# A change to a kernel

A Trainium2 kernel in raw Bass for eight cores. Each change is traced through the code before it is run; then its result is given, and at the end why.

## The inputs

From the reference program:

~~~python
D_MODEL = 2048
BATCH = 1
SEQ = 16384
DEPTH = 1
MIX_WIDTH = D_MODEL
CONV_WIDTH = D_MODEL // 2
ATTN_WIDTH = MIX_WIDTH - CONV_WIDTH
HEAD_DIM = 64
N_HEADS = ATTN_WIDTH // HEAD_DIM
N_KV_HEADS = 2
GQA_GROUP = N_HEADS // N_KV_HEADS
KV_WIDTH = N_KV_HEADS * HEAD_DIM
CONV_KERNEL = 31
WINDOW = 128
BLOCK = 128
ROPE_THETA = 500000.0
ROTARY_DIM = HEAD_DIM // 4
RMS_EPS = 1e-6
LN_EPS = 1e-5
NEG_INF = -1e30
SPLIT_SIZES = (ATTN_WIDTH, KV_WIDTH, KV_WIDTH, ATTN_WIDTH,
               CONV_WIDTH, CONV_WIDTH, CONV_WIDTH)
IN_COLS = sum(SPLIT_SIZES)
SPLIT_POINTS = tuple(int(v) for v in np.cumsum(SPLIT_SIZES)[:-1])
kernel_name = "hymba_conformer_swa_sink_hybrid"
def setup_inputs(seed: int = 0) -> dict:
    key = jax.random.key(seed)
    ks = jax.random.split(key, 16)
    f32 = jnp.float32
    x = jax.random.normal(ks[0], (BATCH, SEQ, D_MODEL), f32)
    positions = jnp.broadcast_to(jnp.arange(SEQ, dtype=jnp.int32), (BATCH, SEQ))
    pre_norm_g = 1.0 + 0.05 * jax.random.normal(ks[1], (DEPTH, D_MODEL), f32)
    w_in = jax.random.normal(ks[2], (DEPTH, D_MODEL, IN_COLS), f32) * D_MODEL ** -0.5
    b_in = 0.02 * jax.random.normal(ks[3], (DEPTH, IN_COLS), f32)
    sinks = jax.random.normal(ks[4], (DEPTH, N_HEADS), f32)
    w_dw = jax.random.normal(ks[5], (DEPTH, CONV_KERNEL, CONV_WIDTH), f32) * CONV_KERNEL ** -0.5
    b_dw = 0.02 * jax.random.normal(ks[6], (DEPTH, CONV_WIDTH), f32)
    conv_ln_g = 1.0 + 0.05 * jax.random.normal(ks[7], (DEPTH, CONV_WIDTH), f32)
    conv_ln_b = 0.02 * jax.random.normal(ks[8], (DEPTH, CONV_WIDTH), f32)
    w_pw = jax.random.normal(ks[9], (DEPTH, CONV_WIDTH, CONV_WIDTH), f32) * CONV_WIDTH ** -0.5
    b_pw = 0.02 * jax.random.normal(ks[10], (DEPTH, CONV_WIDTH), f32)
    w_out = jax.random.normal(ks[11], (DEPTH, MIX_WIDTH, D_MODEL), f32) * MIX_WIDTH ** -0.5
    b_out = 0.02 * jax.random.normal(ks[12], (DEPTH, D_MODEL), f32)
    post_norm_g = 1.0 + 0.05 * jax.random.normal(ks[13], (DEPTH, D_MODEL), f32)
    return {"x": x, "positions": positions, "pre_norm_g": pre_norm_g, "w_in": w_in, "b_in": b_in,
            "sinks": sinks, "w_dw": w_dw, "b_dw": b_dw, "conv_ln_g": conv_ln_g, "conv_ln_b": conv_ln_b,
            "w_pw": w_pw, "b_pw": b_pw, "w_out": w_out, "b_out": b_out, "post_norm_g": post_norm_g}
~~~

## The kernel

This version passes the check below. Parts that the changes do not touch are left out, as marked.

~~~python
import contextlib
import numpy as np
import concourse.bass as bass
import concourse.mybir as mybir
from concourse.bass_utils import run_bass_kernel_spmd
F32 = mybir.dt.float32
BF16 = mybir.dt.bfloat16
I32 = mybir.dt.int32
U8 = mybir.dt.uint8
U16 = mybir.dt.uint16
ALU = mybir.AluOpType
AF = mybir.ActivationFunctionType
SELF_SYNC = {'pe': False, 'act': True, 'dve': True, 'pool': True, 'sp': False}
# ... lines 14 to 30 left out
        self.waits = []
        self.marked = False
        self.dma = None
        self.rank = 0
        self.kn = None
class Ctx:
    ENGS = ('pe', 'act', 'dve', 'pool', 'sp')
# ... lines 38 to 57 left out
    def dsem(self, name):
        s = self.stack.enter_context(self.nc.semaphore("ds_" + name))
        d = _DSem(s, name)
        self.dsems.append(d)
        return d
# ... lines 63 to 65 left out
    def _flat(L):
        out = []
        for t in L:
            if isinstance(t, T):
                out.append(t)
# ... lines 71 to 73 left out
    def _emit(self, E, fn, R, W, dma=None, nowait=False, group=False):
        R = self._flat(R)
        W = self._flat(W)
        deps = []
        if not nowait:
            for t in R:
                if t.w is not None:
                    deps.append(t.w)
            for t in W:
                if t.w is not None:
                    deps.append(t.w)
# ... lines 85 to 88 left out
        for d in deps:
            if d[0] == 'eng':
                _, Fe, seq = d
# ... lines 92 to 97 left out
                op.waits.append(d)
# ... lines 99 to 102 left out
            else:
                _, ds, val = d
# ... lines 105 to 110 left out
                op.waits.append(d)
# ... lines 112 to 114 left out
        self.ops[E].append(op)
# ... lines 116 to 129 left out
    def op(self, E, fn, R=(), W=()):
        return self._emit(E, fn, R, W)
    def dma(self, E, out, in_, ds, R=(), W=(), nowait=False, group=False, **kw):
        return self._emit(E, lambda e: e.dma_start(out=out, in_=in_, **kw), R, W, dma=ds, nowait=nowait, group=group)
    def finish(self, out_sems):
        nc = self.nc
        op = _Op('sp', None, len(self.ops['sp']))
        for ds in out_sems:
            op.waits.append(('dma', ds, ds.count))
        self.ops['sp'].append(op)
# ... lines 140 to 173 left out
        with nc.Block() as block:
            block.tensor(replay('pe'))
            block.scalar(replay('act'))
            block.vector(replay('dve'))
            block.gpsimd(replay('pool'))
            block.sync(replay('sp'))
D = 2048
SEQ = 16384
NCORES = 8
TPC = SEQ // NCORES
HALO = 128
SUP = 1024
NSUP = TPC // SUP
NJ = SUP // 128
NTIL = TPC // 128 + 1
INC = 5376
RMS_EPS = 1e-6
LN_EPS = 1e-5
PI = float(np.pi)
BLK = 512
HW = 32 + SUP
C_BGLUV = 0
C_BGLUG = 8
C_BGC = 16
C_BGA = 24
C_BDW = 32
C_LNG = 40
C_LNB = 48
C_BPW = 56
C_SINK = 64
C_FLAG = 80
C_INVF = 81
C_ID = 89
NCA = C_ID + 128
C_MCUR = NCA
C_MPREV = C_MCUR + 128
C_MSEL = C_MPREV + 128
C_MADD = C_MSEL + 128
C_WDW = C_MADD + 128
C_EYE4 = C_WDW + 8 * 32
NCP = C_EYE4 + 32
class Buf:
    __slots__ = ("ap", "ts", "off", "nbytes")
    def __init__(self, ap, ts, off, nbytes):
        self.ap = ap
        self.ts = ts
        self.off = off
        self.nbytes = nbytes
# ... lines 222 to 234 stand in the diff
    nc = bass.Bass("TRN2", target_bir_lowering=False)
    x_ext = nc.dram_tensor("x_ext", [TPC + HALO, D], F32, kind="ExternalInput").ap()
    pos_t = nc.dram_tensor("pos_t", [128, NTIL], I32, kind="ExternalInput").ap()
    w_in = nc.dram_tensor("w_in", [128, 16 * INC], F32, kind="ExternalInput").ap()
    w_out = nc.dram_tensor("w_out", [128, 16 * D], F32, kind="ExternalInput").ap()
    w_pw = nc.dram_tensor("w_pw", [128, 8 * 1024], F32, kind="ExternalInput").ap()
    cpack_d = nc.dram_tensor("cpack", [128, NCP], F32, kind="ExternalInput").ap()
    gpre_d = nc.dram_tensor("gpre_bc", [128, D], F32, kind="ExternalInput").ap()
    gpost_d = nc.dram_tensor("gpost_bc", [128, D], F32, kind="ExternalInput").ap()
    bout_d = nc.dram_tensor("bout_bc", [128, D], F32, kind="ExternalInput").ap()
    bqkv_d = nc.dram_tensor("bqkv_bc", [128, 1280], F32, kind="ExternalInput").ap()
    out_d = nc.dram_tensor("out", [TPC, D], F32, kind="ExternalOutput").ap()
    def wv(src, col0, ncols, k0=0, nk=16, kt=16):
        return src[:, col0 * kt + k0 * ncols:col0 * kt + (k0 + nk) * ncols].rearrange("p (k n) -> p k n", n=ncols)
    cx = Ctx(nc)
    with cx:
        O_XT = 9216
        O_MIX = O_XT + 36864
        O_WB = O_MIX + 32768
        O_Y = O_WB + 32768
        O_Z = O_Y + 32768
        O_KV = O_Z + 16384
        O_CV = O_KV + 7168
        O_AT = O_CV + 17920
        ARENA = O_AT + 26624
        arena = cx.sb("arena", [128, ARENA], U8)
        BT = [T(f"blk{i}") for i in range(ARENA // BLK)]
        def mk(off, shape, dt):
            n = int(np.prod(shape))
            nb = n * _esz(dt)
            assert off % 4 == 0 and off + nb <= ARENA, (off, nb)
            ap = arena[:, off:off + nb].bitcast(dt)
            if len(shape) == 2:
                ap = ap.rearrange("p (a b) -> p a b", b=shape[1])
            elif len(shape) == 3:
                ap = ap.rearrange("p (a b c) -> p a b c", b=shape[1], c=shape[2])
            elif len(shape) == 4:
                ap = ap.rearrange("p (a b c d) -> p a b c d", b=shape[1], c=shape[2], d=shape[3])
            return Buf(ap, BT[off // BLK:(off + nb - 1) // BLK + 1], off, nb)
        class Bump:
            def __init__(self, start, end):
                self.p = start
                self.end = end
            def __call__(self, shape, dt, align=BLK):
                self.p = (self.p + align - 1) // align * align
                b = mk(self.p, shape, dt)
                self.p += b.nbytes
                assert self.p <= self.end, (self.p, self.end)
                return b
        bp = Bump(0, O_XT)
        def own(shape, dt, name):
            b_ = bp(shape, dt, align=32)
            return Buf(b_.ap, [T(name)], b_.off, b_.nbytes)
# ... lines 288 to 290 left out
        idn = own([128], BF16, "idn")
        nsink = own([16], F32, "nsink")
        bgh = own([8], F32, "bgh")
        ones_f = own([128], F32, "ones_f")
        cs = own([NTIL, 16], F32, "cs")
        smb = [own([8], F32, "sm%d" % i) for i in range(4)]
        sml = own([16], F32, "sml")
        smp = [own([8], F32, "smp%d" % i) for i in range(4)]
        tail = own([8, 32], BF16, "tail")
        kvt = own([3, 128], BF16, "kvt")
        ast = [{n: own([8], F32, n + str(i)) for n in ("nmx", "nm", "esi", "es", "rsum", "den", "rden")} for i in range(3)]
        cpack = [cpa, cpb_]
        class _CP:
            def __getitem__(self, key):
                c = key[1]
                if c.stop <= NCA:
                    return cpa.ap[:, c]
                return cpb_.ap[:, c.start - NCA:c.stop - NCA]
        cp = _CP()
        ident_bf = idn.ap
        mcur_bf = cst_bf.ap[:, 0, :]
        mprev_bf = cst_bf.ap[:, 1, :]
        msel_u = cst_bf.ap[:, 2, :].bitcast(U16)
        psum = cx.ps("psum", [128, 4096], F32)
        bank = [psum[:, i * 512:(i + 1) * 512] for i in range(8)]
        bank_bf = [b.bitcast(BF16) for b in bank]
        BK = [T(f"bk{i}") for i in range(8)]
        rot = {"list": list(range(8)), "i": 0}
        def nbank():
            L = rot["list"]
            b = L[rot["i"] % len(L)]
            rot["i"] += 1
            return b
        s_c = cx.dsem("const")
        s_c2 = cx.dsem("const2")
        s_c3 = cx.dsem("const3")
        s_wq = [cx.dsem("wq%d" % i) for i in range(4)]
        s_gpre = cx.dsem("gpre")
        s_bqkv = cx.dsem("bqkv")
        s_bkv = cx.dsem("bkv")
        s_gpost = cx.dsem("gpost")
        s_bout = cx.dsem("bout")
        s_x = [cx.dsem("x%d" % i) for i in range(5)]
        s_wb = [cx.dsem("wb0"), cx.dsem("wb1")]
        s_kvw = cx.dsem("kvw")
        s_kvw2 = cx.dsem("kvw2")
        s_wo = [cx.dsem("wo0"), cx.dsem("wo1")]
        s_o = [cx.dsem("o%d" % i) for i in range(3)]
        s_x4 = cx.dsem("xr4")
        s_ss = [cx.dsem("ss%d" % i) for i in range(2)]
        scr = nc.dram_tensor("scr", [2, 128, HW], BF16, kind="Internal").ap()
# ... lines 342 to 347 stand in the diff
        s_w3 = [cx.dsem("w3%d" % i) for i in range(2)]
        s_oq = [cx.dsem("oq%d" % i) for i in range(4)]
        XT0 = mk(O_XT, [16, 1152], BF16)
        XT1 = mk(O_XT, [16, 1024], BF16)
        class Pair:
            def __init__(self, name):
                self.a = T(name + "a")
                self.b = T(name + "b")
                self.ts = [self.a, self.b]
        xt_t = [[Pair(f"xt{s}_{j}") for j in range(9)] for s in range(2)]
        def xcol(s, j):
            return j * 128 if s == 0 else (j - 1) * 128
        MIX = mk(O_MIX, [16, SUP], BF16)
        mix_t = [[T(f"mx{k}_{j}") for j in range(NJ)] for k in range(16)]
        mixc = [mk(O_MIX + k * 2048, [SUP], BF16) for k in range(16)]
        WQ0 = mk(O_WB, [2, 16, 256], BF16).ap
        WBUF = [mk(O_WB + i * 16384, [16, 512], BF16) for i in range(2)]
        WO = [mk(O_Y + i * 16384, [16, 512], BF16) for i in range(2)]
        kT = mk(O_KV, [2, 1152], BF16)
        kT_t = [T(f"kt{j}") for j in range(9)]
        V = mk(O_KV + 4608, [9, 2, 64], BF16)
        V_t = [T(f"v{j}") for j in range(9)]
        yT = [[mk(O_Y + c * 4096 + h * 2048, [512], F32) for h in range(2)] for c in range(8)]
        zT = [mk(O_Z + c * 2048, [SUP], BF16) for c in range(8)]
        gateA = [mk(O_Z + c * 2048, [SUP], BF16) for c in range(8)]
        rs = mk(O_CV, [4, HW], BF16)
        hglu = [mk(O_CV + 8704 + i * 2560, [HW], BF16) for i in range(2)]
        diag = [mk(O_CV + 13824 + i * 2048, [8, 4, 32], BF16) for i in range(2)]
        pos_i = mk(O_CV, [NTIL], I32)
        pos_f = mk(O_CV + 512, [NTIL], F32)
        ang = mk(O_CV + 1024, [NTIL, 8], F32)
        rr_us = [mk(O_CV + o_, [NTIL, 8], F32) for o_ in (2048, 5120)]
        rr_k = mk(O_CV + 3072, [NTIL, 8], I32)
        rr_kf = mk(O_CV + 4096, [NTIL, 8], F32)
        C1 = 6.28125
        C2 = float(2 * np.pi - 6.28125)
        def rope_tables():
            cx.op('dve', lambda e: e.tensor_copy(out=pos_f.ap, in_=pos_i.ap), R=[pos_i], W=[pos_f])
            cx.op('dve', lambda e: e.tensor_tensor(
                out=ang.ap, in0=pos_f.ap.unsqueeze(2).broadcast_to([128, NTIL, 8]),
                in1=cp[:, C_INVF:C_INVF + 8].unsqueeze(1).broadcast_to([128, NTIL, 8]), op=ALU.mult),
                R=[pos_f, cpa], W=[ang])
            for which in range(2):
                rr_u = rr_us[which]
                shift = 0.25 if which == 0 else 0.0
                lo, hi = (-1.5 * PI, 0.5 * PI) if which == 0 else (-PI, PI)
                cx.op('dve', lambda e, shift=shift, rr_u=rr_u: e.tensor_scalar(
                    out=rr_u.ap, in0=ang.ap, scalar1=float(1.0 / (2 * np.pi)), scalar2=shift,
                    op0=ALU.mult, op1=ALU.add), R=[ang], W=[rr_u])
# ... lines 397 to 434 left out
        def wload(src, col0, R=()):
# ... lines 436 to 452 left out
        def p1_load(s, j, n, bufs, R=()):
# ... lines 454 to 457 left out
            cx.dma('sp', xb.ap, x_ext[row:row + 128, :], s_x[i], R=R, W=[xb] + extra)
        def p1_sq(s, j, n, bufs, junk=None):
            xs, xns, gp = bufs
            xb = xs[n % len(xs)]
            out = junk or xns[n % len(xns)]
            sm = smp[n % 4]
            extra = xt_t[0] if s == 1 and j == 1 else []
            cx.op('act', lambda e: e.activation(out=out.ap, in_=xb.ap, func=AF.Square, accum_out=sm.ap[:, 0:1]),
                  R=[xb], W=[out, sm] + extra)
            cx.op('act', lambda e: e.activation(out=sm.ap[:, 1:2], in_=sm.ap[:, 0:1], func=AF.Sqrt, scale=1.0 / D,
                                                bias=RMS_EPS), R=[sm], W=[sm])
        def p1_n(s, j, n, bufs):
            xs, xns, gp = bufs
            xb = xs[n % len(xs)]
            xn = xns[n % len(xns)]
            sm = smp[n % 4]
            rsb = sm.ap[:, 1:2]
            cx.op('dve', lambda e: e.reciprocal(out=rsb, in_=rsb), R=[sm], W=[sm])
            cx.op('dve', lambda e: e.scalar_tensor_tensor(
                out=xn.ap, in0=xb.ap, scalar=rsb, in1=gp.ap, op0=ALU.mult, op1=ALU.mult),
                R=[xb, sm, gp], W=[xn])
            return xn
        def p1_a(s, j, n, bufs):
            p1_sq(s, j, n, bufs)
            return p1_n(s, j, n, bufs)
        def p1_b(s, j, xn):
            bA, bB = nbank(), nbank()
            for k in range(16):
                bb = bA if k < 8 else bB
                cx.op('pe', lambda e, k=k, bb=bb: e.transpose(
                    out=bank_bf[bb][:, (k % 8) * 128:(k % 8 + 1) * 128],
                    in_=xn.ap[:, k * 128:(k + 1) * 128], identity=ident_bf),
                    R=[xn, idn], W=[BK[bb]])
            xv = (XT0 if s == 0 else XT1).ap
            c0 = xcol(s, j)
            extra = xt_t[0] if s == 1 and j == 1 else []
            cx.op('act', lambda e: e.copy(
                out=xv[:, 0:8, c0:c0 + 128],
                in_=bank_bf[bA].rearrange("p (k n) -> p k n", n=128)), R=[BK[bA]], W=[xt_t[s][j].a] + extra)
            cx.op('dve', lambda e: e.tensor_copy(
                out=xv[:, 8:16, c0:c0 + 128],
                in_=bank_bf[bB].rearrange("p (k n) -> p k n", n=128)), R=[BK[bB]], W=[xt_t[s][j].b] + extra)
        out_t = [T("out%d" % i) for i in range(NSUP * NJ)]
        nxt = {}
        def superblock(s):
            row0 = s * SUP
            xv = (XT0 if s == 0 else XT1).ap
            xts = xt_t[s]
            def xh(j, k):
                return xts[j].a if k < 8 else xts[j].b
            at = Bump(O_CV, O_AT)
# ... lines 509 to 515 stand in the diff
            rk2 = [at([2, 2, 8], F32) for _ in range(2)]
            if s == 0:
                KVW = mk(O_Z, [16, 256], BF16)
                kvh = [mk(O_Z + 4096 * h, [8, 256], BF16) for h in range(2)]
                bq = mk(O_Z + 8192, [1024], F32)
                bkv = mk(O_Z + 12288, [256], F32)
            else:
                KVW = mk(O_Z, [16, 256], BF16)
                kvh = [KVW, KVW]
                bq = mk(O_XT + 32768, [1024], F32)
                bkv = at([256], F32)
            def rope(src3, dst3, H, jg, r1, r2, RS_, RD_, E='dve', P='act'):
                u = src3[:, :, 0:16].rearrange("p h (t e) -> p h t e", e=8)
                cosb = cs.ap[:, jg, 0:8].unsqueeze(1).unsqueeze(1).broadcast_to([128, H, 2, 8])
                sinb = cs.ap[:, jg, 8:16].unsqueeze(1).unsqueeze(1).broadcast_to([128, H, 2, 8])
                a1 = r1.ap[:, 0:H, :, :]
                a2 = r2.ap[:, 0:H, :, :]
                cx.op(E, lambda e: e.tensor_tensor(out=a1, in0=u, in1=cosb, op=ALU.mult), R=[cs] + RS_, W=[r1])
                cx.op(E, lambda e: e.tensor_tensor(out=a2, in0=u, in1=sinb, op=ALU.mult), R=[cs] + RS_, W=[r2])
                cx.op(E, lambda e: e.tensor_tensor(out=dst3[:, :, 0:8], in0=a1[:, :, 0, :], in1=a2[:, :, 1, :],
                                                       op=ALU.subtract), R=[r1, r2], W=RD_)
                cx.op(E, lambda e: e.tensor_tensor(out=dst3[:, :, 8:16], in0=a1[:, :, 1, :], in1=a2[:, :, 0, :],
                                                       op=ALU.add), R=[r1, r2], W=RD_)
                if P is None:
                    return
                if P == 'act':
                    cx.op('act', lambda e: e.copy(out=dst3[:, :, 16:64], in_=src3[:, :, 16:64]), R=RS_, W=RD_)
                else:
                    cx.op(P, lambda e: e.tensor_copy(out=dst3[:, :, 16:64], in_=src3[:, :, 16:64]), R=RS_, W=RD_)
            cnt = {"kv": 0, "q": 0}
            def kv_a(j):
                n = cnt["kv"]
                cnt["kv"] += 1
                kf, kb, r1, r2 = kvf[n % 3], kb2[n % 3], rk1[n % 2], rk2[n % 2]
                c0 = xcol(s, j)
                b = nbank()
                for k in range(16):
                    cx.op('pe', lambda e, k=k: e.matmul(
                        out=bank[b][:, 0:256], lhsT=xv[:, k, c0:c0 + 128], rhs=KVW.ap[:, k, :],
                        start=(k == 0), stop=(k == 15)), R=[kvh[k // 8], xh(j, k)], W=[BK[b]])
                cx.op('dve', lambda e: e.tensor_tensor(out=kf.ap, in0=bank[b][:, 0:256], in1=bkv.ap,
                                                       op=ALU.add), R=[BK[b], bkv], W=[kf])
                rope(kf.ap[:, 0:128].rearrange("p (h d) -> p h d", d=64), kb.ap[:, :, 0, :], 2, s * 8 + j, r1, r2, [kf], [kb])
                cx.op('dve', lambda e: e.tensor_copy(out=kb.ap[:, :, 1, :], in_=kb.ap[:, :, 0, :]), R=[kb], W=[kb])
                cx.op('dve', lambda e: e.tensor_copy(
                    out=V.ap[:, j, :, :], in_=kf.ap[:, 128:256].rearrange("p (h d) -> p h d", d=64)),
                    R=[kf], W=[V_t[j]])
                return kb
            def kv_b(j, kb):
                bt = nbank()
                for g in range(2):
                    cx.op('pe', lambda e, g=g: e.transpose(
                        out=bank_bf[bt][:, g * 128:(g + 1) * 128], in_=kb.ap[:, g, :, :].rearrange("p a d -> p (a d)"),
                        identity=ident_bf), R=[kb, idn], W=[BK[bt]])
                cx.op('act', lambda e: e.copy(
                    out=kT.ap[:, :, j * 128:(j + 1) * 128],
                    in_=bank_bf[bt][:, 0:256].rearrange("p (g n) -> p g n", n=128)), R=[BK[bt]], W=[kT_t[j]])
            def q_h(b, j, wp, h):
                c0 = xcol(s, j)
                for k in range(16):
                    cx.op('pe', lambda e, k=k: e.matmul(
                        out=bank[b][:, h * 256:(h + 1) * 256], lhsT=xv[:, k, c0:c0 + 128], rhs=WQ0[:, h, k, :],
                        start=(k == 0), stop=(k == 15)), R=[wp[h][k // 8], xh(j, k)], W=[BK[b]])
# ... lines 579 to 585 stand in the diff
                    for k in range(16):
                        if g == 0:
                            cx.op('pe', lambda e, k=k: e.matmul(
                                out=bank[b].rearrange("p (h n) -> p h n", h=2), lhsT=xv[:, k, c0:c0 + 128], rhs=WQ0[:, :, k, :],
                                start=(k == 0), stop=(k == 15)), R=[wq[0][k // 8], wq[1][k // 8], xh(j, k)], W=[BK[b]])
                        else:
                            cx.op('pe', lambda e, k=k: e.matmul(
                                out=bank[b], lhsT=xv[:, k, c0:c0 + 128], rhs=wq.ap[:, k, :],
                                start=(k == 0), stop=(k == 15)), R=[wq, xh(j, k)], W=[BK[b]])
                cx.op('dve', lambda e: e.tensor_tensor(
                    out=f.ap, in0=bank[b], in1=bq.ap[:, g * 512:(g + 1) * 512], op=ALU.add),
                    R=[BK[b], bq], W=[f])
# ... lines 598 to 603 stand in the diff
                    cx.op('pe', lambda e, t=t: e.transpose(
                        out=bank_bf[bt][:, t * 128:(t + 1) * 128], in_=b_.ap[:, t * 128:(t + 1) * 128],
                        identity=ident_bf), R=[b_, idn], W=[BK[bt]])
                cx.op('act', lambda e: e.copy(
                    out=MIX.ap[:, 4 * g:4 * g + 4, (j - 1) * 128:j * 128],
                    in_=bank_bf[bt][:, 0:512].rearrange("p (t n) -> p t n", n=128)),
                    R=[BK[bt]], W=[mix_t[4 * g + t][j - 1] for t in range(4)])
            lag = []
            def later(f, depth=2):
                lag.append(f)
                while len(lag) > depth - 1:
                    lag.pop(0)()
            def drain():
                while lag:
                    lag.pop(0)()
            rot["list"] = list(range(8))
            if s == 0:
                bufs = p1_bufs(0)
                gp = bufs[2]
                grow = mk(O_AT, [D], F32)
                wslot["n"] = 1
                wq0 = [[mk(O_WB + h * 8192 + q * 4096, [8, 256], BF16) for q in range(2)] for h in range(2)]
                wq0f = wq0[0] + wq0[1]
                cx.dma('sp', grow.ap[0:1, :], gpre_d[0:1, :], s_gpre, W=[grow], nowait=True)
                p1_load(0, 1, 0, bufs)
                cx.dma('sp', pos_i.ap, pos_t, s_c2, W=[pos_i], nowait=True)
                cx.dma('sp', cpa.ap, cpack_d[:, 0:NCA], s_c, W=[cpa], nowait=True)
                order = [1, 2, 3, 4, 5, 6, 7, 8, 0]
                for n in (1, 2):
                    p1_load(0, order[n], n, bufs)
                cx.dma('sp', bkv.ap, bqkv_d[:, 1024:1280], s_bkv, W=[bkv])
                p1_load(0, order[3], 3, bufs)
                for h, sem in ((0, s_kvw), (1, s_kvw2)):
                    cx.dma('pool', kvh[h].ap, wv(w_in, 1024, 256, 8 * h, 8), sem, R=[bufs[0][0]], W=[kvh[h]])
                for i in range(4):
                    cx.dma('pool', wq0f[i].ap, wv(w_in, 256 * (i // 2), 256, 8 * (i % 2), 8), s_wq[i], W=[wq0f[i]])
                p1_load(0, order[4], 4, bufs, R=[wq0f[2]])
                cx.dma('sp', bq.ap, bqkv_d[:, 0:1024], s_bqkv, W=[bq])
                onesr = mk(O_AT + 8192, [128], F32)
                cx.op('dve', lambda e: e.memset(onesr.ap, 1.0), W=[onesr])
                cx.op('act', lambda e: e.activation(out=smp[3].ap[:, 0:1], in_=onesr.ap[:, 0:1], func=AF.Sqrt),
                      R=[onesr], W=[smp[3]])
                cx.op('dve', lambda e: e.tensor_copy(out=idn.ap, in_=cp[:, C_ID:C_ID + 128]), R=[cpa], W=[idn])
                gpq = [mk(gp.off + n * 2048, [512], F32) for n in range(4)]
                for n in range(4):
                    cx.op('pe', lambda e, n=n: e.matmul(
                        out=bank[n], lhsT=onesr.ap[0:1, :], rhs=grow.ap[0:1, n * 512:(n + 1) * 512],
                        start=True, stop=True), R=[onesr, grow], W=[BK[n]])
                rope_tables()
# ... lines 653 to 656 left out
                free = [4, 5, 6, 7, 0, 1, 2, 3]
                own_b, xns, kvb, qbb = {}, {}, {}, {}
                xv0 = XT0.ap
                def f_SQ(n):
                    p1_sq(0, order[n], n, bufs, junk)
                def f_SIN(n):
                    rope_sin()
                def f_N(n):
                    xns[n] = p1_n(0, order[n], n, bufs)
                    if n + 5 < 9:
                        p1_load(0, order[n + 5], n + 5, bufs)
                    if n == 3:
                        cx.dma('sp', cpb_.ap, cpack_d[:, NCA:NCP], s_c3, W=[cpb_])
                def f_B(n):
                    bs = own_b['B', n] = [free.pop(0), free.pop(0)]
                    for k in range(16):
                        bb = bs[k // 8]
                        cx.op('pe', lambda e, k=k, bb=bb: e.transpose(
                            out=bank_bf[bb][:, (k % 8) * 128:(k % 8 + 1) * 128],
                            in_=xns[n].ap[:, k * 128:(k + 1) * 128], identity=ident_bf),
                            R=[xns[n], idn], W=[BK[bb]])
                def f_E(n, h):
                    b = own_b['B', n][h]
                    c0 = xcol(0, order[n])
                    o_ = xv0[:, 8 * h:8 * h + 8, c0:c0 + 128]
                    i_ = bank_bf[b].rearrange("p (k n) -> p k n", n=128)
                    if h == 0:
                        cx.op('act', lambda e: e.copy(out=o_, in_=i_), R=[BK[b]], W=[xts[order[n]].a])
                    else:
                        cx.op('dve', lambda e: e.tensor_copy(out=o_, in_=i_), R=[BK[b]], W=[xts[order[n]].b])
                    free.append(b)
# ... lines 688 to 691 left out
                def f_KV(n):
                    j = order[n]
                    c0 = xcol(0, j)
                    b = own_b['KV', n] = free.pop(0)
                    for k in range(16):
                        cx.op('pe', lambda e, k=k: e.matmul(
                            out=bank[b][:, 0:256], lhsT=xv0[:, k, c0:c0 + 128], rhs=KVW.ap[:, k, :],
                            start=(k == 0), stop=(k == 15)), R=[kvh[k // 8], xh(j, k)], W=[BK[b]])
                def f_K1(n):
                    b = own_b['KV', n]
                    kf, kb, r1, r2 = kvf[n % 3], kb2[n % 3], rk1[n % 2], rk2[n % 2]
                    cx.op('dve', lambda e: e.tensor_tensor(out=kf.ap, in0=bank[b][:, 0:256], in1=bkv.ap,
                                                           op=ALU.add), R=[BK[b], bkv], W=[kf])
                    free.append(b)
                    rope(kf.ap[:, 0:128].rearrange("p (h d) -> p h d", d=64), kb.ap[:, :, 0, :], 2, order[n], r1, r2,
                         [kf], [kb], 'dve', None)
                def f_K2(n):
                    kf, kb = kvf[n % 3], kb2[n % 3]
                    cx.op('act', lambda e: e.copy(
                        out=kb.ap[:, :, 0, 16:64],
                        in_=kf.ap[:, 0:128].rearrange("p (h d) -> p h d", d=64)[:, :, 16:64]), R=[kf], W=[kb])
                def f_K3(n):
                    j = order[n]
                    kf, kb = kvf[n % 3], kb2[n % 3]
                    cx.op('dve', lambda e: e.tensor_copy(out=kb.ap[:, :, 1, :], in_=kb.ap[:, :, 0, :]), R=[kb], W=[kb])
                    cx.op('dve', lambda e: e.tensor_copy(
                        out=V.ap[:, j, :, :], in_=kf.ap[:, 128:256].rearrange("p (h d) -> p h d", d=64)),
                        R=[kf], W=[V_t[j]])
                def f_KT(n):
                    kb = kb2[n % 3]
                    b = own_b['KT', n] = free.pop(0)
                    for g in range(2):
                        cx.op('pe', lambda e, g=g: e.transpose(
                            out=bank_bf[b][:, g * 128:(g + 1) * 128], in_=kb.ap[:, g, :, :].rearrange("p a d -> p (a d)"),
                            identity=ident_bf), R=[kb, idn], W=[BK[b]])
                def f_KE(n):
                    j = order[n]
                    b = own_b['KT', n]
                    cx.op('act', lambda e: e.copy(
                        out=kT.ap[:, :, j * 128:(j + 1) * 128],
                        in_=bank_bf[b][:, 0:256].rearrange("p (g n) -> p g n", n=128)), R=[BK[b]], W=[kT_t[j]])
                    free.append(b)
                def f_QA(n):
                    own_b['Q', n] = free.pop(0)
                    q_h(own_b['Q', n], order[n], wq0, 0)
                def f_QB(n):
                    q_h(own_b['Q', n], order[n], wq0, 1)
                def f_QF(n):
                    b, f = own_b['Q', n], qf[n % 2]
                    cx.op('dve', lambda e: e.tensor_tensor(out=f.ap, in0=bank[b], in1=bq.ap[:, 0:512], op=ALU.add),
# ... lines 742 to 771 stand in the diff
                        steps[name](int(n))
                play(SEQ_A)
                wq1 = wq[0]
                late_consts()
                cnt["q"] = 8
                rot["i"] = 0
            else:
                wq0, wq1 = nxt["wq"]
                for j in range(1, 9):
                    b_ = q_a(0, j, wq0)
                    later(lambda j=j, b_=b_: q_b(0, j, b_))
                cx.dma('sp', bkv.ap, bqkv_d[:, 1024:1280], s_bkv, W=[bkv])
                cx.op('act', lambda e: e.copy(out=kT.ap[:, :, 0:128], in_=kvt.ap[:, 0:2, :]), R=[kvt], W=[kT] + kT_t)
                cx.op('dve', lambda e: e.tensor_copy(out=V.ap[:, 0, :, :], in_=kvt.ap[:, 2, :].rearrange("p (g d) -> p g d", d=64)),
                      R=[kvt], W=[V] + V_t)
                for j in range(1, 9):
                    kb = kv_a(j)
                    later(lambda j=j, kb=kb: kv_b(j, kb))
            wga = [wload(w_in, 1280), None]
            for j in range(1, 9):
# ... lines 792 to 798 stand in the diff
                    b = nbank()
                    c0 = xcol(s, 1) + t2 * 512
                    for k in range(16):
                        cx.op('pe', lambda e, k=k, b=b, c0=c0, c=c: e.matmul(
                            out=bank[b], lhsT=wga[c // 4].ap[:, k, (c % 4) * 128:(c % 4 + 1) * 128],
                            rhs=xv[:, k, c0:c0 + 512], start=(k == 0), stop=(k == 15)),
                            R=[wga[c // 4]] + xts[1 + 4 * t2:5 + 4 * t2], W=[BK[b]])
                    cx.op('act', lambda e, b=b, t2=t2, c=c: e.activation(
                        out=gateA[c].ap[:, t2 * 512:(t2 + 1) * 512], in_=bank[b], func=AF.Silu,
                        bias=cp[:, C_BGA + c:C_BGA + c + 1]), R=[BK[b], cpa], W=[gateA[c]])
                    drain()
                if c == 3:
                    wgl = [wload(w_in, 2304), None, None, None]
            wgl[1] = wload(w_in, 2304 + 512)
            eb = [mk(O_AT + i * 4096, [8, 128], F32) for i in range(2)]
            pn = [mk(O_AT + 8192 + i * 2048, [8, 128], BF16) for i in range(2)]
            ptb = mk(O_AT + 12288, [8, 128], BF16)
            ptc = [mk(O_AT + o_, [8, 128], BF16) for o_ in (14336, 24576)]
            ub = [mk(O_AT + 16384 + i * 2048, [512], F32) for i in range(2)]
            vb = [mk(O_AT + 20480 + i * 2048, [512], F32) for i in range(2)]
            ysum = [mk(O_MIX + 24576 + i * 2048, [512], F32) for i in range(2)]
            qsum = [mk(O_MIX + 28672 + i * 2048, [512], F32) for i in range(2)]
            sq = [mk(O_MIX + 20480 + i * 2048, [512], F32) for i in range(2)]
            mixhi = [t for k in range(8, 16) for t in mix_t[k]]
            rot["list"] = [0, 1, 3]
            if s == 0:
                GRP = [(96, 0, 352), (448, 352, 352), (800, 704, 352)]
            else:
                GRP = [(0, 32, 352), (352, 384, 352), (704, 736, 320)]
            cnt["glu"] = 0
            cnt["y"] = 0
            def glu_group(c, gi):
                ue = 2 * c + gi // 2 if gi != 1 else None
                st, h0, n = GRP[gi]
                wbuf = wgl[c // 2]
                o = (c % 2) * 256
                hg = hglu[c % 2]
                t_lo = (st // 128) if s == 0 else 1 + st // 128
                t_hi = ((st + n - 1) // 128) if s == 0 else 1 + (st + n - 1) // 128
                RX = xts[t_lo:t_hi + 1]
                u = ub[cnt["glu"] % 2]
                v = vb[cnt["glu"] % 2]
                cnt["glu"] += 1
                bv = nbank()
                for k in range(16):
                    cx.op('pe', lambda e, k=k: e.matmul(
                        out=bank[bv][:, 0:n], lhsT=wbuf.ap[:, k, o:o + 128],
                        rhs=xv[:, k, st:st + n], start=(k == 0), stop=(k == 15)), R=[wbuf.h[k // 8]] + RX, W=[BK[bv]])
                cx.op('act', lambda e: e.activation(
# ... lines 848 to 880 left out
            def conv_store(c):
                cx.dma('sp', scr[c % 2], hglu[c % 2].ap, s_ss[c % 2], R=[hglu[c % 2]], W=[scr_t[c % 2]])
            def conv_shuffle(c):
                for i in range(4):
                    cx.dma('sp', rs.ap[32 * i:32 * (i + 1), :, 0:HW - i],
# ... lines 886 to 916 left out
            def att_s(ui):
                g, j = units[ui]
                st = ast[ui % 3]
                for t in range(4):
                    for eh in range(2):
                        b = 4 + 2 * eh + t // 2
                        cx.op('pe', lambda e, b=b, eh=eh, t=t: e.matmul(
                            out=bank[b][:, (t % 2) * 256:(t % 2) * 256 + 256],
                            lhsT=MIX.ap[64 * eh:64 * eh + 64, 4 * g + t, (j - 1) * 128:j * 128],
                            rhs=kT.ap[64 * eh:64 * eh + 64, g, (j - 1) * 128:(j + 1) * 128],
                            start=True, stop=True, tile_position=(64 * eh, 0)),
                            R=[kT_t[j - 1], kT_t[j], mix_t[4 * g + t][j - 1]], W=[BK[b]])
# ... lines 929 to 964 left out
            def att_d(ui):
                pu, pc = pn[ui % 2], ptc[ui % 2]
                cx.dma('sp', pc.ap, pu.ap.rearrange("p h k -> p (h k)"), s_pt[ui % 2], R=[pu], W=[pc], transpose=True)
# ... lines 968 to 973 left out
            def att_o(ui):
# ... lines 975 to 986 left out
                cx.op('dve', lambda e: e.tensor_tensor(
                    out=MIX.ap[:, 4 * g:4 * g + 4, (j - 1) * 128:j * 128],
                    in0=bank[OB].rearrange("p (t q) -> p t q", q=128), in1=arena_gate(g, j), op=ALU.mult),
                    R=[BK[OB]] + gateA[4 * g:4 * g + 4], W=[mix_t[4 * g + t][j - 1] for t in range(4)])
# ... lines 991 to 1005 left out
            for c in range(8):
# ... lines 1007 to 1029 left out
                if c < (NJ if s + 1 < NSUP else NJ - 1):
                    r0 = row0 + c * 128
                    cx.dma('sp', out_d[r0:r0 + 128, :], x_ext[r0 + HALO:r0 + HALO + 128, :], s_cp, W=[out_t[s * NJ + c]],
# ... lines 1033 to 1060 left out
            mean_sb = [lnb([512], F32) for _ in range(2)]
            rstd_sb = [lnb([512], F32) for _ in range(2)]
            tln = [lnb([512], F32) for _ in range(4)]
# ... lines 1064 to 1071 left out
            for t2 in range(2):
                cx.op('act', lambda e, t2=t2: e.copy(out=mean_sb[t2].ap, in_=bank[4 + t2]),
# ... lines 1074 to 1116 left out
            for c2 in range(8):
                for t2 in range(2):
# ... lines 1119 to 1125 left out
                    cx.op('dve', lambda e, b=b, c2=c2, msl=msl: e.scalar_tensor_tensor(
                        out=msl, in0=bank[b], scalar=cp[:, C_BPW + c2:C_BPW + c2 + 1], in1=msl,
                        op0=ALU.add, op1=ALU.mult),
                        R=[BK[b], mixc[8 + c2], cpa], W=[mixc[8 + c2]] + mix_t[8 + c2][4 * t2:4 * t2 + 4])
                if c2 % 4 == 3:
                    w3.append(wload_half(w_out, 1536, c2 // 4, 16, s_w3))
# ... lines 1132 to 1137 left out
            if more:
                yf.append(mk(O_AT + 16384, [D], F32))
# ... lines 1140 to 1143 left out
            cx.dma('sp', bout.ap, bout_d, s_bout, W=[bout])
            cx.dma('sp', gpost.ap, gpost_d, s_gpost, W=[gpost])
            def o_mm(j, n):
                b = nbank()
                y = yf[y_of[j]]
                for k in range(16):
                    cx.op('pe', lambda e, k=k: e.matmul(
                        out=bank[b], lhsT=MIX.ap[:, k, j * 128:(j + 1) * 128], rhs=wo[n][k][0].ap[:, wo[n][k][1], :],
                        start=(k == 0), stop=(k == 15)), R=[wo[n][k][0], mix_t[k][j]], W=[BK[b]])
# ... lines 1153 to 1155 left out
            def o_load(j):
                r_in = row0 + HALO + j * 128
                xr = xr_of[j]
                cx.dma('sp', xr.ap, x_ext[r_in:r_in + 128, :], s_x4, W=[xr])
            def o_fin(j):
# ... lines 1161 to 1165 left out
                cx.op('act', lambda e: e.activation(
                    out=MIX.ap[:, :, j * 128:(j + 1) * 128], in_=y.ap.rearrange("p (k n) -> p k n", n=128), func=AF.Square,
                    accum_out=ssb), R=[y], W=[sm] + [mix_t[k][j] for k in range(16)])
# ... lines 1169 to 1174 left out
            def o_last(j):
# ... lines 1176 to 1181 left out
                for n in range(4):
                    b = nbank()
                    for k in range(16):
                        cx.op('pe', lambda e, k=k, b=b, n=n: e.matmul(
                            out=bank[b], lhsT=MIX.ap[:, k, j * 128:(j + 1) * 128], rhs=wo[n][k][0].ap[:, wo[n][k][1], :],
                            start=(k == 0), stop=(k == 15)), R=[wo[n][k][0], mix_t[k][j]], W=[BK[b]])
# ... lines 1188 to 1201 left out
                for n in range(4):
# ... lines 1203 to 1205 left out
                    cx.dma('sp', out_d[r_out:r_out + 128, n * 512:(n + 1) * 512], zq[n].ap, s_oq[n], R=[zq[n]])
            if more:
                bufs = p1_bufs(1)
                cx.dma('sp', bufs[2].ap, gpre_d, s_gpre, R=[w2], W=[bufs[2]])
# ... lines 1210 to 1216 left out
            def p1_step(t):
                if not more or t > 8:
                    return
                p1_b(1, t, pend.pop(t))
# ... lines 1221 to 1226 left out
            def o_call(j, n):
# ... lines 1228 to 1234 left out
                if k in PB:
                    t = 1 + PB.index(k)
                    p1_step(t)
                    if t == 8:
                        cx.dma('sp', bq1.ap, bqkv_d[:, 0:1024], s_bqkv, W=[bq1])
# ... lines 1240 to 1251 left out
            if more:
# ... lines 1253 to 1264 left out
                nxt["wq"].append(wload(w_in, 512))
# ... lines 1266 to 1282 left out
def _host_inputs(x, positions, pre_norm_g, w_in, b_in, sinks, w_dw, b_dw, conv_ln_g, conv_ln_b,
# ... lines 1284 to 1295 left out
    def chunks(w, sizes):
        kt = w.shape[0] // 128
        parts, c0 = [], 0
        for n in sizes:
            parts.append(w[:, c0:c0 + n].reshape(kt, 128, n).transpose(1, 0, 2).reshape(128, kt * n))
# ... lines 1301 to 1337 left out
    for c in range(NCORES):
# ... lines 1339 to 1347 left out
        cpk = cpack.copy()
# ... lines 1349 to 1351 left out
        in_maps.append({
# ... lines 1353 to 1365 left out
~~~

## The check

Each version is built for the chip and then run in the instruction-level simulator with its race detector on. The run must end, and the outputs must be finite and agree with the reference within bounds. A version can fail by a data race, a semaphore race, a deadlock, NaN or inf, wrong values, a read of memory that it has not written, or a refusal by the build. The simulator fills memory that was never written with NaN and refuses most reads of bytes that still belong to an earlier tile.

## Change 1, to the kernel above

~~~diff
--- before.py
+++ after.py
@@ -222,13 +222,12 @@
 def _esz(dt):
     return 2 if dt in (BF16, U16) else (1 if dt == U8 else 4)
 SEQ_A = """
-SQ.0 SQ.1 N.0 N.1 B.0 SQ.2 Eb.0 B.1 Ea.0 SIN.0 N.2 Ea.1 Eb.1 B.2 Ea.2 Eb.2 SQ.3 KV.0 N.3 KV.1 KV.2
-K1.0 K1.1 K2.0 B.3 Ea.3 K1.2 QA.0 K2.1 Eb.3 K2.2 QA.1 K3.0 K3.1 K3.2 KT.0 KT.1 KE.0 KT.2 QA.2 KE.1
-KE.2 QA.3 KV.3 QB.0 K1.3 SQ.4 QB.1 QF.0 K2.3 QR.0 N.4 QB.2 QF.1 SQ.5 B.4 QT.0 QE.0 QR.1 QF.2 K3.3
-QB.3 Eb.4 Ea.4 N.5 QR.2 KT.3 QA.4 QT.1 QE.1 KE.3 SQ.6 QF.3 B.5 QT.2 QR.3 QB.4 Eb.5 Ea.5 N.6 QE.2
-QT.3 SQ.7 QA.5 QF.4 B.6 QR.4 QE.3 N.7 QB.5 Ea.6 SQ.8 QT.4 Eb.6 B.7 QF.5 QA.6 Ea.7 QR.5 Eb.7 N.8 QE.4
-QB.6 QT.5 QF.6 QE.5 B.8 QR.6 QA.7 Ea.8 Eb.8 QT.6 QE.6 QB.7 KV.4 QF.7 QR.7 KV.5 K1.4 K2.4 K3.4 QT.7
-KV.6 QE.7 K1.5 K2.5 KT.4 K3.5 KE.4 KV.7 K1.6 K2.6 KT.5 K1.7 KE.5 KV.8 K3.6 K2.7 K3.7 K1.8
+SQ.0 SQ.1 N.0 N.1 B.0 SQ.2 Eb.0 B.1 Ea.0 SIN.0 N.2 Ea.1 Eb.1 B.2 Ea.2 Eb.2 SQ.3 KV.0 N.3 KV.1 KV.2 K1.0 K1.1
+K2.0 B.3 Ea.3 K1.2 QA.0 K2.1 Eb.3 K2.2 QA.1 K3.0 K3.1 K3.2 KT.0 KT.1 KE.0 KT.2 QA.2 KE.1 KE.2 QA.3 KV.3 QB.0
+K1.3 SQ.4 QB.1 QF.0 K2.3 QR.0 QT.0 N.4 QB.2 QF.1 SQ.5 B.4 QR.1 QT.1 QF.2 K3.3 QB.3 Eb.4 Ea.4 N.5 QR.2 QT.2
+KT.3 QA.4 KE.3 SQ.6 QF.3 B.5 QR.3 QT.3 QB.4 Eb.5 Ea.5 N.6 SQ.7 QA.5 QF.4 B.6 QR.4 QT.4 N.7 QB.5 Ea.6 SQ.8 Eb.6
+B.7 QF.5 QA.6 Ea.7 QR.5 QT.5 Eb.7 N.8 QB.6 QF.6 B.8 QR.6 QT.6 QA.7 Ea.8 Eb.8 QB.7 KV.4 QF.7 QR.7 QT.7 KV.5
+K1.4 K2.4 K3.4 KV.6 K1.5 K2.5 KT.4 K3.5 KE.4 KV.7 K1.6 K2.6 KT.5 K1.7 KE.5 KV.8 K3.6 K2.7 K3.7 K1.8
 """
 SEQ_B = ("KT.6 KE.6 KT.7 KE.7 K2.8 K3.8", "KT.8 KE.8")
 def build_program():
@@ -342,6 +341,7 @@
         scr_t = [T("scr%d" % i) for i in range(2)]
         s_pt = [cx.dsem("pt%d" % i) for i in range(2)]
         s_rs = cx.dsem("rs")
+        s_qt = [cx.dsem("qt%d" % i) for i in range(4)]
         s_wh = [[cx.dsem("wh%d%d" % (i, h)) for h in range(2)] for i in range(2)]
         s_cp = cx.dsem("cp")
         s_pw = [cx.dsem("pw%d" % i) for i in range(2)]
@@ -509,7 +509,8 @@
             qf = [at([512], F32) for _ in range(2)]
             kvf = [at([256], F32) for _ in range(3)]
             kb2 = [at([2, 2, 64], BF16) for _ in range(3)]
-            qb = [at([512], BF16) for _ in range(2)]
+            NQ = 4 if s == 0 else 2
+            qb = [at([512], BF16) for _ in range(NQ)]
             rt1 = [at([8, 2, 8], F32) for _ in range(2)]
             rt2 = [at([8, 2, 8], F32) for _ in range(2)]
             rk1 = [at([2, 2, 8], F32) for _ in range(2)]
@@ -579,7 +580,7 @@
             def q_a(g, j, wq, done=None, E='dve'):
                 n = cnt["q"]
                 cnt["q"] += 1
-                f, b_, r1, r2 = qf[n % 2], qb[n % 2], rt1[n % 2], rt2[n % 2]
+                f, b_, r1, r2 = qf[n % 2], qb[n % NQ], rt1[n % 2], rt2[n % 2]
                 c0 = xcol(s, j)
                 b = nbank() if done is None else done
                 if done is None:
@@ -598,6 +599,9 @@
                 rope(f.ap.rearrange("p (h d) -> p h d", d=64), b_.ap.rearrange("p (h d) -> p h d", d=64),
                      8, s * 8 + j, r1, r2, [f], [b_], E, 'pool' if E == 'pool' else 'dve')
                 return b_
+            def q_d(g, j, b_):
+                cx.dma('sp', MIX.ap[:, 4 * g:4 * g + 4, (j - 1) * 128:j * 128], b_.ap, s_qt[j % 4], R=[b_],
+                       W=[mix_t[4 * g + t][j - 1] for t in range(4)], transpose=True)
             def q_b(g, j, b_):
                 bt = nbank()
                 for t in range(4):
@@ -742,30 +746,17 @@
                           R=[BK[b], bq], W=[f])
                     free.append(b)
                 def f_QR(n):
-                    f, b_ = qf[n % 2], qb[n % 2]
+                    f, b_ = qf[n % 2], qb[n % NQ]
                     rope(f.ap.rearrange("p (h d) -> p h d", d=64), b_.ap.rearrange("p (h d) -> p h d", d=64),
                          8, order[n], rt1[n % 2], rt2[n % 2], [f], [b_], 'pool', 'pool')
                     if n == 3:
                         wq.append(wload(w_in, 512))
                 def f_QT(n):
-                    b_ = qb[n % 2]
-                    b = own_b['QT', n] = free.pop(0)
-                    for t in range(4):
-                        cx.op('pe', lambda e, t=t: e.transpose(
-                            out=bank_bf[b][:, t * 128:(t + 1) * 128], in_=b_.ap[:, t * 128:(t + 1) * 128],
-                            identity=ident_bf), R=[b_, idn], W=[BK[b]])
-                def f_QE(n):
-                    j = order[n]
-                    b = own_b['QT', n]
-                    cx.op('act', lambda e: e.copy(
-                        out=MIX.ap[:, 0:4, (j - 1) * 128:j * 128],
-                        in_=bank_bf[b][:, 0:512].rearrange("p (t n) -> p t n", n=128)),
-                        R=[BK[b]], W=[mix_t[t][j - 1] for t in range(4)])
-                    free.append(b)
+                    q_d(0, order[n], qb[n % NQ])
                 wq = []
                 steps = {"SQ": f_SQ, "SIN": f_SIN, "N": f_N, "B": f_B, "Ea": f_Ea, "Eb": f_Eb, "KV": f_KV, "K1": f_K1,
                          "K2": f_K2, "K3": f_K3, "KT": f_KT, "KE": f_KE, "QA": f_QA, "QB": f_QB, "QF": f_QF, "QR": f_QR,
-                         "QT": f_QT, "QE": f_QE}
+                         "QT": f_QT}
                 def play(text):
                     for tok in text.split():
                         name, n = tok.split(".")
@@ -792,7 +783,10 @@
                 b_ = q_a(1, j, wq1)
                 if s == 0 and j < 3:
                     play(SEQ_B[j - 1])
-                later(lambda j=j, b_=b_: q_b(1, j, b_))
+                if s == 0:
+                    q_d(1, j, b_)
+                else:
+                    later(lambda j=j, b_=b_: q_b(1, j, b_))
             wga[1] = wload(w_in, 1792)
             for c in range(8):
                 for t2 in range(2):
~~~

### Trace

1. The diff, hunk by hunk.
 - `SEQ_A`: the `QE.n` tokens go, and each `QT.n` now follows `QR.n`. `QT.0` moves ahead of `N.4`.
 - Four new semaphores, `s_qt[0..3]`.
 - `qb` grows from 2 to `NQ = 4` buffers of 1024 B when `s == 0`; it stays at 2 for `s == 1`.
 - `q_a` indexes `qb[n % NQ]`.
 - New `q_d`: an SP DMA transpose from `b_` to `MIX[:, 4g:4g+4, (j-1)*128:j*128]` on `s_qt[j % 4]`.
 - `f_QR` uses `qb[n % NQ]`. `f_QT` becomes `q_d`, and `f_QE` with its PSUM bank is removed.
 - The g=1 loop calls `q_d` at once for s=0 and keeps the lagged `q_b` for s=1.

2. Bank list after the reorder. `free` starts with 8.
 - `B.0` leaves 6, `Eb.0` 7, `B.1` 5; after `Ea.0 Ea.1 Eb.1` it is 8. `KV.0..2` leave 5.
 - Mid-way: `KT.2 QA.2` bring it to 3, `KE.1 KE.2` to 5, `QA.3 KV.3` to 3, `K1.3` to 4, `QF.0` to 5, `QF.1` to 6, `B.4` to 4.
 - The tail: `B.8` leaves 6, `QA.7` 5, `Ea.8 Eb.8` 7, `K1.8` ends at 8.
 - The minimum is 3, so no pop from an empty list. Bank ownership is still carried by `BK[b]`.

3. Does the new order use a rotated buffer before its old reader is emitted?
 - `qf` (2 slots): `QF.2` follows `QR.0`, `QF.3` follows `QR.1`, `QF.7` follows `QR.5`.
 - `kb2`/`kvf` (3 slots): `K1.3` follows `KT.0` and `K3.0`; `K1.5` follows `KT.2`; `K1.7` follows `KT.4` and `K3.4`; `K1.8` follows `KT.5` and `K3.5`.
 - `QA.6` follows `Ea.6 Eb.6`, `QA.7` follows `Ea.7 Eb.7`, and `KV.8` follows `Ea.8 Eb.8`. `N.8` follows `B.7`.
 - No value is overwritten ahead of its use, and every step except the `QE` ones is still present.

4. `qb` rotation and the semaphore. Could two DMAs in flight share one `s_qt`?
 - n=0, j=1: `qb[0]`, `s_qt[1]` to 16. n=3, j=4: `qb[3]`, `s_qt[0]`. n=4, j=5: `qb[0]`, `s_qt[1]` to 32.
 - After `cnt["q"] = 8`, g=1 starts at n=8, j=1: `qb[0]`, `s_qt[1]` to 48; the last, n=15, j=8, uses `qb[3]`, `s_qt[0]`.
 - Slot and semaphore stay paired. `QR.4` lists `[b_]` in W and the DMA lists `R=[b_]`, so the rope writes wait for DMA 0's full 16 if readers enter the dependencies; those lines of `_emit` are left out.
 - DMA 4 reads what `QR.4` wrote, so its increments begin only after the first 16 are in. The Trainium skill's DMA page warns that two DMAs in flight on one semaphore can fill each other's count; the buffer reuse keeps that from arising.

5. Does the DMA start after all of `b_` is written? In phase 1 the last writer is the pool `tensor_copy` of columns 16:64; earlier writers of the same T are chained by W dependencies and `pool` has `SELF_SYNC` true. In `q_a` for g=1 the engine is `dve`, also chained. `R=[b_]` waits on that last writer.

6. Operand legality of `q_d`.
 - Source `[128, 512]` bf16 in SBUF, destination `[128, 4, 128]` bf16 in SBUF, issued from SP. The DMA page asks for HWDGE, 2-byte data, a multiple of 16 partitions and 32-byte alignment.
 - `O_MIX` = 46080 and the column offset is (j-1)*256 B, both multiples of 32. Row step is 2048 B.
 - Mapping: `out[p, t, q] = b_[q, t*128+p]`, the same block-wise mapping that `att_d` uses with `[128, 8, 128]`. That equals the removed PE transposes plus `act` copy.
 - The destination is strided between blocks, where `att_d` writes a contiguous one. The Trainium skill does not say that such a destination is refused; a small risk remains.

7. Two transpose streams at once? `q_d` and `att_d` are both issued from SP, so they form one stream as the DMA page defines it. Pool DMAs such as `kvh` are casting loads without transpose. No silent-corruption pair appears in the printed lines.

8. Deadlock on the SP queue: could a waiting `QT` block a load? The in-phase loads are emitted in `N.0` to `N.3`, with `cpb_` at `N.3`, all before `QT.0`. Every wait refers to an op emitted earlier, so emission order is a valid order for all in-order queues. `QR.4` on pool waits for DMA 0, which waits only for `QR.0`.

9. Space in `at`, bytes from `O_CV`: `qf` 4096, `kvf` to 7168, `kb2` to 8704, `qb` to 12800, `rt1` to 13824, `rt2` to 14848. `rk1` starts at 14848 and 15360, `rk2` at 15872 and 16384, ending 16512. The limit is 17920. It fits.

10. Overlays at the moved offsets. `rt2` now lies on `diag[0]` (13824). Both come from `mk` with block T's, so accesses are ordered. Contents would matter only if `diag` were filled before the g=1 `q_a` calls. `late_consts` is left out; with two `diag` buffers for eight channels, a per-channel fill is the natural reading. `rs` and `hglu` also pick up the DMA's read of `qb` through the blocks.

11. MIX writers and readers. `mix_t` T's are separate from the block T's of `mk`, so an overlay on MIX rows 0-3 would not be tracked. Could a phase 1 buffer lie there? `xns`, `gp`, `junk` and x slots 0-3 are used through n=8, while the old `QE.0` already wrote rows 0-3 after `B.4`. Only x slot 4, read last by `N.4`, could have lived there, and `QT.0` now precedes `N.4`. `p1_bufs` is left out, so nothing printed shows such an overlay. Rows 4-7 for g=1 come after the q matmuls, which follow `B.8` on PE, hence after `N.8`.

12. Readers: `att_s` lists `mix_t[4 * g + t][j - 1]` in R, so PE waits on the matching `s_qt` count. For s=1 `q_b` is unchanged. With no `later` calls for s=0, `drain()` is a no-op there.

13. Weighing. No step reached a failure. The riskiest new access is the strided SP transpose into `MIX` with `qb` reused every four tiles; the pairing of `qb[n % NQ]` with `s_qt[j % 4]` plus `R=[b_]` closes it. The residue is the unseen `p1_bufs` layout against the earlier `QT.0`, and the strided destination. The forecast is that it passes.

Verdict before the run: it passes the check (chance of passing: 75 in 100).

### Result

The version passed the check. It also gave the right result on a Trainium2 chip.

## Why change 1 passed

A near version failed with a semaphore race:

~~~text
SemaphoreRace: Pool (I-9745) waits for semaphore $138 ds_qt1 >= 16, which can be met by SP (I-10017) (incremented it to 16) and also by SP (I-10021) (incremented it to 32): on hardware the wait may pass after either.
~~~

From that version to this one:

~~~diff
--- before.py
+++ after.py
@@ -342,5 +342,5 @@
         s_pt = [cx.dsem("pt%d" % i) for i in range(2)]
         s_rs = cx.dsem("rs")
-        s_qt = [cx.dsem("qt%d" % i) for i in range(2)]
+        s_qt = [cx.dsem("qt%d" % i) for i in range(4)]
         s_wh = [[cx.dsem("wh%d%d" % (i, h)) for h in range(2)] for i in range(2)]
         s_cp = cx.dsem("cp")
@@ -601,5 +601,5 @@
                 return b_
             def q_d(g, j, b_):
-                cx.dma('sp', MIX.ap[:, 4 * g:4 * g + 4, (j - 1) * 128:j * 128], b_.ap, s_qt[j % 2], R=[b_],
+                cx.dma('sp', MIX.ap[:, 4 * g:4 * g + 4, (j - 1) * 128:j * 128], b_.ap, s_qt[j % 4], R=[b_],
                        W=[mix_t[4 * g + t][j - 1] for t in range(4)], transpose=True)
             def q_b(g, j, b_):
~~~

The riskiest point is the completion count of `q_d`. Tile n of superblock 0 uses `qb[n % NQ]` with `NQ = 4` and j = n + 1 for n = 0 to 7. With `s_qt[j % 4]`, each semaphore therefore serves exactly one `qb` slot. DMA 0 (j = 1) raises `s_qt[1]` to 16, and the next user is DMA 4 (j = 5). DMA 4 has `R=[b_]`, so it follows `QR.4`. `QR.4` rewrites `qb[0]` and waits for DMA 0's 16. No second increment can start before the first count is complete.

The near version used two semaphores, `s_qt[j % 2]`. DMA 2 (j = 3) then also increments `ds_qt1`, to 32, but it reads `qb[2]` and waits for `QR.2`; nothing makes it wait for DMA 0. The increments of `ds_qt1` to 16 and to 32 are those of its first two DMAs, the ones with j = 1 and j = 3, so they are DMA 0 and DMA 2. The printed Pool step that rewrites the `qb[0]` DMA 0 read is `QR.4`, so the message's Pool wait for `ds_qt1 >= 16` is its wait.

The message reports a wait that either of two increments can meet, so that on hardware it may pass after either. The DMA page supports it: two DMAs in flight on one semaphore can fill each other's count. The near version on a chip: not run.

The trace in hindsight. Step 4 decided it: the slot and semaphore stay paired, so no two DMAs in flight share a count. Its claim that readers enter the dependencies rests on left-out lines of `_emit`; the message's Pool wait supports it.

Step 10 is false: "`rs` and `hglu` also pick up the DMA's read of `qb`". `rs` takes 4 × 1056 × 2 = 8448 bytes and its blocks end at 8704, where `qb` begins; only `hglu` overlaps `qb`. Its view of `diag` was a guess, and step 11 rested on the unseen `p1_bufs`.

The passes settle the strided transpose destination of step 6, on the simulator and the chip, and give the right result with the earlier `QT.0`.

To carry over. When DMAs rotate over buffers and semaphores, check that each increment a wait does not count is ordered after that wait or after the increments it counts; here that holds because four semaphores match four `qb` slots and each slot's rewrite waits.
